# A change to a kernel

A Trainium2 kernel in raw Bass. Each change is traced through the code before it is run; then its result is given, and at the end why.

## The inputs

From the reference program:

~~~python
D_MODEL = 1024
BATCH = 1
SEQ = 256
DEPTH = 2
DEC_BATCH = 8
DEC_SEQ = 4
PAST_LEN = 256
PAGE_SIZE = 128
HEAD_DIM = 64
H_A = 8
H_B = 8
MIX_W_EVEN = (H_A + H_B) * HEAD_DIM
DIL_PATTERNS = ((128, 1), (512, 4), (2048, 16))
WINDOW_MAX = 2048
DIL_Q_BLOCK = 64
SB_Q_BLOCK = 128
SB_BIAS_INIT = -6.0
H_C = 4
DK_C = 128
DV_C = 128
H_D = 16
P_D = 64
N_D = 64
G_D = 4
D_INNER_D = H_D * P_D
CONV_W = 4
CONV_DIM = D_INNER_D + 2 * G_D * N_D
MIX_W_ODD = H_C * DV_C + D_INNER_D
IN_W_ODD = 2 * H_C * DK_C + 2 * H_C * DV_C + D_INNER_D + CONV_DIM + H_D
CHUNK = 64
D_FF = 2816
N_EXPERTS = 8
TOP_K = 2
D_FF_E = 3584
N_EVEN = (DEPTH + 1) // 2
N_ODD = DEPTH // 2
EPS = 1e-6
kernel_name = 'hybrid_dilated_stickbreak_hgrn2_mamba2_step'
~~~

The reference program's inputs, by name, type and shape:

~~~text
x_prompt: float32 [1, 256, 1024]
x_sample: float32 [8, 4, 1024]
cache_win_k: float32 [8, 1, 256, 8, 64]
cache_win_v: float32 [8, 1, 256, 8, 64]
cache_sb_k: float32 [20, 1, 128, 8, 64]
cache_sb_v: float32 [20, 1, 128, 8, 64]
page_table: int32 [8, 2]
state_hgrn: float32 [8, 1, 4, 128, 128]
state_ssm: float32 [8, 1, 16, 64, 64]
state_conv: float32 [8, 1, 3, 1536]
norm_mix_even: float32 [1, 1024]
w_in_even: float32 [1, 1024, 3072]
w_out_even: float32 [1, 1024, 1024]
sb_bias: float32 [1, 8]
norm_ffn_even: float32 [1, 1024]
w1_ffn: float32 [1, 1024, 2816]
w3_ffn: float32 [1, 1024, 2816]
w2_ffn: float32 [1, 2816, 1024]
norm_mix_odd: float32 [1, 1024]
w_in_odd: float32 [1, 1024, 4624]
hgrn_lb_logits: float32 [2, 512]
hgrn_gain: float32 [1, 512]
conv_w: float32 [1, 4, 1536]
conv_b: float32 [1, 1536]
dt_bias: float32 [1, 16]
a_log: float32 [1, 16]
d_skip: float32 [1, 16]
ssm_gain: float32 [1, 1024]
w_out_odd: float32 [1, 1536, 1024]
norm_ffn_odd: float32 [1, 1024]
w_router: float32 [1, 1024, 8]
we1: float32 [1, 8, 1024, 3584]
we3: float32 [1, 8, 1024, 3584]
we2: float32 [1, 8, 3584, 1024]
norm_final: float32 [1024]
~~~

## The kernel

This version passes the check below. Parts that the changes do not touch are left out, as marked.

~~~python
from contextlib import ExitStack, nullcontext
import concourse.bass as bass
import numpy as np
from concourse import mybir
F32 = mybir.dt.float32
F32R = mybir.dt.float32r
I32 = mybir.dt.int32
ALU = mybir.AluOpType
ACT = mybir.ActivationFunctionType
AX = mybir.AxisListType.X
P = 128
D = 1024
DC = D // P
TP = 256
NB, NT = 8, 4
TS = NB * NT
# ... lines 17 to 26 left out
HM = 16
# ... lines 28 to 96 left out
    core = {k: np.asarray(v, np.float32) for k, v in c.items()}
# ... lines 98 to 110 left out
    al, on = [], []
# ... lines 112 to 131 left out
    at, out = 0, {}
# ... lines 133 to 136 left out
class Count:
    def __init__(self, sem):
        self.sem, self.total, self.base = sem, 0, 0
    def up(self, by=1):
        self.total += by
        return self.sem, by
    def at(self, n):
        assert self.base + n > 0
        return self.sem, self.base + n
    def all(self):
        return self.sem, self.total
class Kernel:
# ... lines 149 to 157 left out
        self.core = self.sb(ctx, "core", [P, self.core_n])
# ... lines 159 to 175 left out
    def count(self, name):
        if name not in self.counts:
            self.counts[name] = Count(self.ctx.enter_context(self.nc.semaphore(name)))
        return self.counts[name]
# ... lines 180 to 186 left out
    def const(self, name):
        a, b = self.core_at[name]
        return self.core[:, a:b]
# ... lines 190 to 204 left out
    def slot(self, n, how, width):
        flat = self.ring[:, n % EARLY_SLOTS, :]
        if how == "cols":
            return flat[:, 0:DC * width].rearrange("p (k n) -> p k n", k=DC)
        if how == "rows":
            return flat[:, 0:width * D].rearrange("p (k n) -> p k n", k=width)
        return flat.rearrange("p (k w n) -> p k w n", k=DC, w=2)
# ... lines 212 to 228 left out
class LateNorm:
# ... lines 230 to 256 left out
    def sum(self, pe, bank):
        pe.wait_ge(*self.folded.at(3))
        pe.matmul(self.k.ps[:, bank, 0:T], self.k.const("ones"), self.k.act[:, 0, :], start=True, stop=True).then_inc(*self.summed.up())
# ... lines 260 to 302 left out
        at = slice(2 * n, 2 * n + 2)
# ... lines 304 to 367 left out
    def products(self, pe, out, h, cols, rows, x, first, last, source=None, lo_at=None):
# ... lines 369 to 381 left out
class RouterHead:
# ... lines 383 to 396 left out
        at = k.core_at["ssd_past"][0]
# ... lines 398 to 479 left out
    def choose(self, dve):
        k, lg, gt, eq, chosen = self.k, self.lg, self.gt, self.eq, self.chosen
        def then(ins):
            ins.then_inc(*self.step.up())
            dve.wait_ge(*self.step.all())
        dve.wait_ge(*self.step.all())
# ... lines 486 to 498 left out
def gemm_rows(k, tag, first, total, x, source=None, norm=None, head=None, weights=None, hidden=None, late=None, within=None):
# ... lines 500 to 502 left out
    last = len(halves) - 1
    with ExitStack() as s:
# ... lines 505 to 512 left out
        with k.stage(within) as block:
# ... lines 514 to 568 left out
            def _(dve):
# ... lines 570 to 590 left out
                for m in range(DC):
                    dve.wait_ge(*half_done.at(last + m + 1))
# ... lines 593 to 600 left out
def stage_load_qkv(k, qkv, keys, bias, bias8, pages):
# ... lines 602 to 606 left out
    with ExitStack() as s:
# ... lines 608 to 617 left out
        with k.stage() as block:
# ... lines 619 to 640 left out
            def _(pe):
# ... lines 642 to 652 left out
                ident = k.const("ident")
                pe.wait_ge(*vec_in.at(16))
                pe.transpose(k.ps[:, 0, 0:NVEC], rows[0:NVEC, :], ident[0:NVEC, 0:NVEC]).then_inc(*vec_ready.up())
# ... lines 656 to 747 left out
def stage_attention(k, qkv, v_tokens, k_tokens, keys, soft0, prob, x, own, bias, bias8, pages):
# ... lines 749 to 752 left out
    with ExitStack() as s:
# ... lines 754 to 769 left out
        scored, taken, z_ready, exped, shifted, weighed, turned, copied, mixed, out = (k.count(n) for n in (
# ... lines 771 to 778 left out
        act_step, dve_step, v_stored = k.count("act_step"), k.count("dve_step"), k.count("stored")
# ... lines 780 to 786 left out
        with k.stage() as block:
            @block.sync
            def _(sp):
# ... lines 790 to 816 left out
                sp.wait_ge(*pages_in.all())
# ... lines 818 to 827 left out
            def _(pe):
                ident = k.const("ident")
# ... lines 830 to 952 left out
                pe.wait_ge(*k.count("tables_in").all())
                pe.wait_ge(*bias_in.all())
# ... lines 955 to 1007 left out
            def _(dve):
                def then(ins, sig=dve_step):
                    ins.then_inc(*sig.up())
                    dve.wait_ge(*sig.all())
# ... lines 1012 to 1043 left out
                def end_weights(i):
# ... lines 1045 to 1054 left out
                    dve.tensor_tensor(zz, zz, pp, ALU.subtract).then_inc(*shifted.up())
# ... lines 1056 to 1060 left out
                def place(u):
                    if u >= UNITS:
                        return
                    for r in range(2):
# ... lines 1065 to 1067 left out
                        dve.tensor_copy(dst, src.rearrange("p c (b t) -> p c b t", t=NT)).then_inc(*placed.up())
# ... lines 1069 to 1095 left out
                def take_turned_s(u):
                    dve.wait_ge(*turned_s.at(u + 1))
                    dve.tensor_copy(probTs[:, 0:2, :], k.ps[:, 7, 0:2 * P].rearrange("p (j n) -> p j n", j=2)).then_inc(*dve_step.up())
# ... lines 1099 to 1121 left out
                dve.wait_ge(*k.count("tables_in").all())
# ... lines 1123 to 1192 left out
            def _(act):
                def then(ins, sig=act_step):
                    ins.then_inc(*sig.up())
                    act.wait_ge(*sig.all())
# ... lines 1197 to 1223 left out
                def exps(i):
# ... lines 1225 to 1236 left out
                    else:
                        ss = soft[i % 2][:, :, 0:W]
                        if i >= first_new_key + 2:
                            act.wait_ge(*shifted.at(i - first_new_key - 1))
# ... lines 1241 to 1243 left out
                def stick(i):
                    if i < N_STEPS and steps[i][0] == 1:
                        W = P * (steps[i][1] + 1)
                        act.wait_ge(*shifted.at(i - first_new_key + 1))
# ... lines 1248 to 1396 left out
        self.rounded, self.rest, self.before = k.count("rounded"), k.count("rest"), 0
# ... lines 1398 to 1483 left out
    hidden.before = FC - 1
# ... lines 1485 to 1488 left out
def stage_in_odd(k, norm, weights, proj, conv_in, conv_in_s, dt, xc, hg, dta, par):
# ... lines 1490 to 1499 left out
    old, decay, last = dta["old"], dta["decay"], dta["last"]
    par_in, raw_ready, log_ready, a_ready, dt_done, sums, ended, diffed = (k.count("d_" + n) for n in (
        "par_in", "raw", "log", "a", "dt", "sums", "ended", "diff"))
    act_step, dve_step = k.count("act_step"), k.count("dve_step")
    acum, wend = dta["acum"], dta["wend"]
# ... lines 1505 to 1512 left out
    with ExitStack() as s:
# ... lines 1514 to 1516 left out
        with k.stage() as block:
# ... lines 1518 to 1525 left out
            def _(sp):
# ... lines 1527 to 1529 left out
                for n in range(2):
                    sp.dma_start(dta["skip"][64 * n:64 * n + 64, :], by_pair[n].broadcast_to([64, 8]), allow_slow_non_contiguous=True).then_inc(*par_in.up(16))
# ... lines 1532 to 1575 left out
            def leave(dve, p):
# ... lines 1577 to 1579 left out
                if m < DT:
                    by_sample = [v[:, TP:T].rearrange("p (b t) -> p b t", t=NT) for v in (bank, rstd)]
                    dve.tensor_tensor(conv_in_s[:, m - X, :, 3:3 + NT], *by_sample, ALU.mult).then_inc(*placed.up())
# ... lines 1583 to 1585 left out
            def _(act):
                def then(ins):
                    ins.then_inc(*act_step.up())
                    act.wait_ge(*act_step.all())
# ... lines 1590 to 1595 left out
                def extra(g):
# ... lines 1597 to 1617 left out
                    if g == 12:
                        act.wait_ge(*diffed.at(2))
                        act.activation(wend[:, :], wend[:, :], ACT.Exp).then_inc(*ended.up())
# ... lines 1621 to 1645 left out
            def _(dve):
                def then(ins, sig=dve_step):
                    ins.then_inc(*sig.up())
                    dve.wait_ge(*sig.all())
                def conv(c0):
                    for j in range(1, 4):
                        for c in (c0, c0 + 1):
                            if j == 1:
                                dve.wait_ge(*first_tap.at(c + 1))
                            else:
                                dve.wait_ge(dve_step.sem, dve_step.total - (0 if j == 3 and c > c0 else 1))
                            dve.scalar_tensor_tensor(outp(c), conv_in[:, c, j:j + TP], w(j, c), outp(c), ALU.mult, ALU.add)\
                               .then_inc(*(tapped if j == 3 else dve_step).up())
# ... lines 1659 to 1661 left out
                def extra(g):
# ... lines 1663 to 1704 left out
                    if g == 12:
                        dve.wait_ge(*sigmoids.at(2))
                        then(dve.tensor_tensor(f, f, wide(rest), ALU.mult))
                        dve.tensor_tensor(f, f, wide(low), ALU.add).then_inc(*dve_step.up())
                        dve.tensor_tensor(keep, keep, wide(rest), ALU.mult).then_inc(*dve_step.up())
                    if g == 14:
                        await_chunks(dve, range(Q, Q + 4))
                        dve.wait_ge(*dve_step.all())
                        dve.tensor_tensor(hg["q"], proj[:, Q:Q + 4, :], f, ALU.mult).then_inc(*dve_step.up())
# ... lines 1714 to 1716 left out
                    if g == 15:
                        dve.tensor_copy(last[:, :, 0:3], conv_in[:, :, TP:TP + 3]).then_inc(*dve_step.up())
                        dve.tensor_copy(last[:, :, 3:27].rearrange("p c (b r) -> p c b r", r=3), conv_in_s[:, :, :, NT:NT + 3])\
                           .then_inc(*dve_step.up())
# ... lines 1721 to 1743 left out
def stage_hgrn(k, proj, hg, mixed_out, dt, dta, par):
    q, v, gate = proj[:, Q:Q + 4, :], proj[:, V:V + 4, :], proj[:, G:G + 4, :]
    k0, q0, decay = hg["k"], hg["q"], dta["decay"]
    dtt, at_s, last = dta["tok"], dta["tok_s"], dta["last"]
# ... lines 1748 to 1750 left out
    written, small_in = k.count("vals_in").all(), k.count("keys_in2")
    dve_step = k.count("dve_step")
    with ExitStack() as s:
# ... lines 1754 to 1764 left out
        vbd = k.sb(s, "v_by_sample", [P, NB, P])
        from_state = k.sb(s, "y_from_state", [P, P])
        k.sb(s, "room_for_decays", [P, 896 - 8 * 64 - TS])
        state = k.sb(s, "hgrn_state", [P, NB, 4, P])
# ... lines 1769 to 1773 left out
        n_ = {x: k.count(x) for x in names}
# ... lines 1775 to 1796 left out
        by_head = lambda x: x.rearrange("p (c t) -> p c t", c=4)
# ... lines 1798 to 1802 left out
        with k.stage() as block:
            @block.sync
            def _(sp):
                sp.dma_start(state[:, :, :, :].rearrange("p b c v -> p (b c) v"),
# ... lines 1807 to 1810 left out
                heads = dta["rows_s_dram"].ap().rearrange("(J q u) t -> q J u t", J=2, q=4)
# ... lines 1812 to 1814 left out
                for u in range(2):
                    sp.dma_start(dta["ebc"][64 * u:64 * u + 64, :, :], heads[u].unsqueeze(0).broadcast_to([64, 8, TS])).then_inc(*small_in.up(16))
                dta["rows_s_in"] = small_in.all()
                for dst, src in zip(ssm_parts(dta["ssm"]), ssm_dram_parts(k.ins["state_ssm"])):
                    sp.dma_start(dst, src).then_inc(*k.count("late_in").up(16))
                dta["ssm_in"] = k.count("late_in").all()
# ... lines 1821 to 1823 left out
                def store_states(eng, hf):
                    eng.dma_start(k.outs[11][4 * hf:4 * hf + 4].rearrange("b a c k v -> k (b a c) v"),
                                  state[:, 4 * hf:4 * hf + 4, :, :].rearrange("p b c v -> p (b c) v")).then_inc(*n_["stored"].up(16))
                sp.wait_ge(*n_["state_new"].at(4))
                store_states(sp, 0)
                def store_rest(eng):
                    store_states(eng, 1)
                    eng.dma_start(k.outs[10][0, 0].rearrange("c k v -> k c v"), statep).then_inc(*last_stored.up(16))
                    dta["states_stored"], dta["last_stored"] = n_["stored"].all(), last_stored.all()
                dta["store_rest"] = store_rest
            @block.vector
            def _(dve):
                def then(ins, sig=dve_step):
                    ins.then_inc(*sig.up())
                    dve.wait_ge(*sig.all())
# ... lines 1839 to 1852 left out
                def gather(l):
                    dve.wait_ge(*dotted(l, 1))
                    mask = k.const("level")[:, 64 * l + 64:64 * l + 128].bitcast(I32)
                    if l <= 1:
                        dve.copy_predicated(att_s[:, :], k.const("level_samples")[:, TS * l + TS:TS * l + 2 * TS].bitcast(I32),
                                            k.ps[:, samples_bank(l), 0:TS]).then_inc(*dve_step.up())
                    then(dve.copy_predicated(att64[:, :, :], mask.unsqueeze(1).broadcast_to([P, 8, 64]), blocks_of(bank_of(l))), n_["level_in"])
                def new_state(i):
                    hf, c = i // 4, i % 4
                    dve.wait_ge(*n_["state_dot"].at(i + 1))
                    if i >= 4:
                        at = state[:, 4 * hf:4 * hf + 4, c, :]
                        dve.wait_ge(*n_["scaled"].at(i - 3))
                        dve.tensor_tensor(at, at, k.ps[:, SIDE[i], :].rearrange("p (b v) -> p b v", b=4), ALU.add).then_inc(*n_["state_new"].up())
                        return
                    for b in range(4 * hf, 4 * hf + 4):
                        last = TP // 4 + b
                        ins = dve.scalar_tensor_tensor(state[:, b, c, :], state[:, b, c, :], decay[4][:, c, last:last + 1],
# ... lines 1871 to 1881 left out
                dve.tensor_tensor(att_s[:, :], k.ps[:, 7, 0:TS], k.const("level_samples")[:, 0:TS], ALU.mult).then_inc(*dve_step.up())
                then(dve.tensor_tensor(att64[:, :, :], blocks_of(5), k.const("level")[:, 0:64].unsqueeze(1).broadcast_to([P, 8, 64]), ALU.mult),
                     n_["level_in"])
                dve.wait_ge(*dve_step.all())
# ... lines 1886 to 1893 left out
                rp, rss = by_head(prompt_of(rs)), by_head(sample_of(rs))
# ... lines 1895 to 1906 left out
                dve.tensor_tensor(out[:, :, TP:T], by_head(k.ps[:, 2, 0:P]), rss, ALU.mult).then_inc(*n_["out"].up())
# ... lines 1908 to 1913 left out
            def _(act):
# ... lines 1915 to 1934 left out
                def scale_state(i):
                    hf, c = i // 4, i % 4
                    for b in range(4 * hf, 4 * hf + 4):
                        at = TP // 4 + b
                        ins = act.mul(state[:, b, c, :], state[:, b, c, :], decay[4][:, c, at:at + 1])
# ... lines 1940 to 1951 left out
                own = q_own[:, :, :].rearrange("p c (b u) -> p c b u", u=TS + NT)[:, :, :, 0:NT]
                act.copy(own, ql[:, :, TP:T].rearrange("p c (b t) -> p c b t", t=NT)).then_inc(*n_["qe_done"].up())
                take_last(0)
                act.wait_ge(*n_["tokens_copied"].at(3))
                for b in range(NB):
                    ins = act.mul(vbd[:, b, :], vs[:, :], k.const("batch_of")[:, b:b + 1])
# ... lines 1958 to 1978 left out
                act.copy(dtt[:, :, :], k.ps[:, 5, 0:96].rearrange("p (i n) -> p i n", i=2)).then_inc(*dt_copied.up())
                for w in range(4):
                    r = slice(TS * w, TS * w + TS)
                    act.copy(at_s[r, :, :, :], k.ps[r, 5, 96:144].rearrange("p (m J q u) -> p q m J u", m=3, J=2, q=4)[:, w]).then_inc(*dt_copied.up())
# ... lines 1983 to 1995 left out
            def _(pe):
                ident = k.const("ident")
# ... lines 1998 to 2011 left out
                def turn_samples(bank, x):
                    for c in range(4):
                        mm = pe.matmul(k.ps[TS * c:TS * c + TS, bank, 0:P], x[:, c, TP:T], ident, start=True, stop=True, skip_group_check=True)
                    return mm
                def turn_tokens(bank, x, i):
                    for c in range(4):
                        mm = pe.transpose(k.ps[:, bank, P * c:P * c + P], tile(x, c, i), ident)
# ... lines 2019 to 2064 left out
                def turn_last(n):
                    for c in range(4):
                        mm = pe.transpose(k.ps[0:27, (2, 5, 2)[n], P * c:P * c + P], last[:, 4 * n + c, :], ident)
# ... lines 2068 to 2088 left out
                for b in range(NB):
                    for c in range(4):
                        mm = pe.matmul(k.ps[TS * c:TS * c + TS, 7, 0:P], q_own[:, c, TS * b:TS * b + TS], state[:, b, c, :],
                                       start=b == 0, stop=b == NB - 1, skip_group_check=True)
# ... lines 2093 to 2098 left out
                for m, src in enumerate((dta["acum"], dt, dta["wend"])):
                    for i in range(2):
                        pe.transpose(k.ps[:, 5, 48 * i + 16 * m:48 * i + 16 * m + 16], src[:, P * i:P * i + P], ident[0:HM, 0:HM])
                    for w in range(4):
                        mm = pe.matmul(k.ps[TS * w:TS * w + TS, 5, 96 + 16 * m:112 + 16 * m], src[:, TP:T], ident[0:HM, 0:HM], start=True, stop=True,
# ... lines 2104 to 2112 left out
                def sum_squares(n):
# ... lines 2114 to 2117 left out
                    pe.matmul(k.ps[:, SUM[n], 0:src.shape[1]], k.const("ones"), src, start=True, stop=True).then_inc(*n_["sum"].up())
# ... lines 2119 to 2129 left out
                pe.matmul(k.ps[:, 2, 0:P], from_state[:, :], ident, start=False, stop=True).then_inc(*n_["y_dot"].up())
# ... lines 2131 to 2144 left out
def ssm_parts(x):
    y = x[:, :, :, :].rearrange("p b (J w v) n -> p b J w v n", w=2, v=2)
    return [y[:, :, :, w, v, :].rearrange("p b J n -> p (b J) n") for v in range(2) for w in range(2)]
def ssm_dram_parts(x):
    y = x.rearrange("b a (J v w u) p n -> v w (u p) (b a J) n", v=2, w=2, u=2)
    return [y[v, w] for v in range(2) for w in range(2)]
def load_rows(k, sp, dta, n):
# ... lines 2152 to 2154 left out
    dta["rows_in"].append(landed.all())
def stage_ssd(k, proj, xc, dta, mixed_out, source):
    dtt, at_s, rows, rows_s, ebc = (dta[x] for x in ("tok", "tok_s", "rows", "rows_s", "ebc"))
    first_out = 4
    dve_step = k.count("dve_step")
    with ExitStack() as s:
        by_skip = k.sb(s, "diagonals_of_skip", [P, 8, P])
        xt = k.sb(s, "x_tokens", [P, 2, D])
        xs = k.sb(s, "x_samples", [P, 2, 2, P])
# ... lines 2164 to 2169 left out
        bs = k.sb(s, "b_samples", [P, 2, 64])
        xw = k.sb(s, "x_weighted", [P, 2, D])
        bbd = k.sb(s, "b_by_sample", [P, 2, NB, 64])
        statep = k.sb(s, "ssm_state_p", [P, 8, 64])
        state = dta["ssm"]
        act_flat = k.act[:, :, :].rearrange("p c t -> p (c t)")
        own_n = NB * (2 * TS + NT) + TS
        c_own = act_flat[:, 0:2 * own_n].rearrange("p (g n) -> p g n", g=2)
        ys, inter = (act_flat[:, 2 * own_n + 8 * TS * i:2 * own_n + 8 * TS * i + 8 * TS].rearrange("p (j t) -> p j t", j=8) for i in range(2))
        y_tok = act_flat[:, 2 * own_n + 16 * TS:2 * own_n + 16 * TS + 2 * P].rearrange("p (w n) -> p w n", w=2)
        spare = proj[:, 0:16, :].rearrange("p c t -> p (c t)")
        stT = spare[:, 0:4096].rearrange("p (b q n) -> p b q n", b=NB, q=4)
        names = ("tokens_turned", "cb_dot", "cb_copied", "diff", "exp", "scores", "y_dot", "y_taken",
# ... lines 2183 to 2191 stand in the diff
        quarter = lambda q: slice(TS * q, TS * q + TS)
        SUM_BANKS, STATE_BANKS = (4, 7, 4, 7), (0, 1, 2, 3, 5, 6, 0, 1)
        with k.stage() as block:
            @block.sync
            def _(sp):
                dta["store_rest"](sp)
                for n in range(2):
                    sp.wait_ge(*n_["diff"].at(2 * n + 2))
                    load_rows(k, sp, dta, 2 + n)
                sp.wait_ge(*n_["statep"].at(1))
                sp.dma_start(k.outs[12][0, 0].rearrange("(j u) p n -> (u p) j n", u=2), statep[:, :, :]).then_inc(*k.count("kv_stored").up(16))
                dta["statep_stored"] = k.count("kv_stored").all()
                def store_states(eng):
                    for src, dst in zip(ssm_parts(state), ssm_dram_parts(k.outs[13])):
                        eng.dma_start(dst, src).then_inc(*n_["stored"].up(16))
                    eng.wait_ge(*n_["stored"].all())
                source.store_states = store_states
            @block.tensor
            def _(pe):
                ident = k.const("ident")
                def y_prompt(j):
# ... lines 2213 to 2218 left out
                    if j == 0:
                        pe.wait_ge(*skip_made.at(1))
                    pe.matmul(k.ps[:, bank, 0:TP], by_skip[:, j, :], xc[:, j, 0:TP], start=True, stop=False, skip_group_check=True)
                    for u in range(2):
                        pe.matmul(k.ps[half(u), bank, 0:TP], xt[:, 0, half(2 * j + u)], m[:, u, 0:TP], start=False, stop=False, skip_group_check=True)
                    for u in range(2):
                        mm = pe.matmul(k.ps[half(u), bank, P:TP], xt[:, 1, half(2 * j + u)], m[:, u, TP:TP + P], start=False, stop=True,
                                       skip_group_check=True)
                    mm.then_inc(*n_["y_dot"].up())
                def turn_x(n):
                    for c in range(4):
                        mm = pe.transpose(k.ps[:, n, P * c:P * c + P], xc[:, 4 * (n % 2) + c, P * (n // 2):P * (n // 2) + P], ident)
# ... lines 2231 to 2235 left out
                def turn_states(b):
                    if b == 0:
                        pe.wait_ge(*dta["ssm_in"])
                        pe.wait_ge(*x_taken.at(5))
# ... lines 2240 to 2243 left out
                    for q in range(4):
                        mm = pe.transpose(k.ps[:, b % 4, P * q:P * q + P], state[:, b, 2 * q:2 * q + 2, :].rearrange("p v n -> p (v n)"), ident)
                    mm.then_inc(*n_["st_turned"].up())
                def state_samples(i):
                    if i == 0:
                        pe.wait_ge(*n_["by_sample"].at(1))
                        pe.wait_ge(*n_["xw"].at(3))
# ... lines 2251 to 2256 left out
                    pe.matmul(k.ps[:, STATE_BANKS[i], :], xs[r, 1, i // 4, :], bbd[r, i // 4, :, :], start=True, stop=True)\
                      .then_inc(*n_["state_dot"].up())
                def sum_squares(g):
# ... lines 2260 to 2266 left out
                    for u in range(2):
                        mm = pe.matmul(k.ps[:, SUM_BANKS[g], 0:T], k.const("ones"), dta["sq"][:, 2 * g + u, :], start=u == 0, stop=u == 1)
# ... lines 2269 to 2277 left out
                pe.wait_ge(*x_taken.at(1))
                for j in range(8):
                    mm = pe.matmul(k.ps[quarter(j % 4), 0, P * (j // 4):P * (j // 4) + P], xc[:, j, TP:T], ident, start=True, stop=True,
# ... lines 2281 to 2283 left out
                pe.wait_ge(*x_taken.at(3))
                for j in range(8):
                    mm = pe.matmul(k.ps[quarter(j % 4), 1, P * (j // 4):P * (j // 4) + P], xc[:, 8 + j // 4, TP:T], ident, start=True, stop=True,
                                   skip_group_check=True)
                mm.then_inc(*n_["tokens_turned"].up())
                for i in range(2):
                    for c in range(2):
                        mm = pe.transpose(k.ps[:, 2, 256 * i + P * c:256 * i + P * c + P], xc[:, 8 + c, P * i:P * i + P], ident)
                mm.then_inc(*n_["tokens_turned"].up())
                pe.wait_ge(*x_taken.at(4))
                for q in range(4):
                    for J in range(2):
                        r = half(q // 2)
                        mm = pe.matmul(k.ps[quarter(q), 3 + q // 2, TS * J:TS * J + TS], xc[r, 8 + J, TP:T], xc[r, 10 + J, TP:T], start=True, stop=True,
# ... lines 2298 to 2307 left out
                pe.wait_ge(*n_["xw"].at(2))
                for j in range(8):
                    for i in range(2):
                        mm = pe.matmul(k.ps[:, 7, 64 * j:64 * j + 64], xw[:, i, P * j:P * j + P], bt[:, i, half(j // 2)],
# ... lines 2312 to 2316 left out
                for b in range(NB):
                    for g in range(2):
                        mm = pe.matmul(k.ps[half(g), 4, 0:TP], c_own[:, g, 2 * TS * b:2 * TS * b + 2 * TS],
                                       stT[:, b, 2 * g:2 * g + 2, :].rearrange("p q n -> p (q n)"), start=b == 0, stop=b == NB - 1, skip_group_check=True)
# ... lines 2321 to 2324 left out
                for w in range(2):
                    mm = pe.transpose(k.ps[:, 0, P * w:P * w + P], y_tok[:, w, :], ident)
                mm.then_inc(*n_["inter_dot"].up())
                pe.wait_ge(*scores_s.at(1))
                for J in range(2):
                    for u in range(2):
                        for q in range(4):
                            mm = pe.matmul(k.ps[half(u), 1 + q, TS * J:TS * J + TS], xs[quarter(q), 0, J, half(u)], decs[quarter(q), J, u, :],
# ... lines 2333 to 2346 left out
                sum_squares(3)
                pe.wait_ge(*n_["state_new"].at(5))
                k.warm(pe, 5, 1)
            @block.vector
            def _(dve):
                def then(ins, sig=dve_step):
                    ins.then_inc(*sig.up())
                    dve.wait_ge(*sig.all())
                def score(j):
                    m = dec[j % 4]
                    dve.wait_ge(*n_["exp"].at(j + 1))
                    dve.tensor_tensor(m[:, :, :], m[:, :, :], gm[:, j // 2, :].unsqueeze(1).broadcast_to([P, 2, 384]), ALU.mult)\
                       .then_inc(*n_["scores"].up())
                def take(j):
# ... lines 2361 to 2377 stand in the diff
                    i, u = n // 2, n % 2
                    dve.wait_ge(*n_["tokens_turned"].at(nth))
                    dt = dtt[:, i, 16 + 8 * u:24 + 8 * u].unsqueeze(2).broadcast_to([P, 8, 64])
                    dve.tensor_tensor(by_head(xt[:, i, 512 * u:512 * u + 512]), by_head(k.ps[:, n, :]), dt, ALU.mult).then_inc(*x_taken.up())
# ... lines 2382 to 2389 stand in the diff
                dve.wait_ge(*n_["cb_copied"].at(1))
                score(0)
                take_cb(1)
                take_x(1, 3)
                take_x(3, 4)
                take_cb(2)
                take_cb(3)
                score(1)
                dve.wait_ge(*n_["tokens_turned"].at(5))
                dts = at_s[:, 1, :, :].rearrange("p J u -> p (J u)").unsqueeze(2).broadcast_to([P, 4, 64])
                dve.tensor_tensor(by_head(xs[:, 0, :, :].rearrange("p J n -> p (J n)")), by_head(k.ps[:, 0, 0:TP]), dts, ALU.mult).then_inc(*x_taken.up())
                dve.wait_ge(*dta["last_stored"])
                take(0)
                dve.wait_ge(*n_["cb_dot"].at(5))
                for n in range(2):
                    r = half(n)
                    dve.tensor_tensor(gms[r, :, :], k.ps[r, 3 + n, 0:2 * TS].rearrange("p (J t) -> p J t", J=2),
                                      k.const("ssd_past_s")[r, :].unsqueeze(1).broadcast_to([64, 2, TS]), ALU.mult).then_inc(*n_["cb_copied"].up())
                dve.wait_ge(*n_["cb_copied"].at(4))
                score(2)
                take(1)
                dve.wait_ge(*n_["zeroed"].at(1))
                for par in range(2):
                    r, step = half(par), 2 * TS + NT
                    dve.tensor_copy(c_own[r, :, TS * par:TS * par + NB * step].rearrange("p g (b z) -> p g b z", b=NB)[:, :, :, 0:NT],
# ... lines 2415 to 2427 stand in the diff
                take(3)
                source.take_pair(dve, 0)
                score(5)
                dve.wait_ge(*exp_s.at(1))
# ... lines 2432 to 2447 stand in the diff
                dve.wait_ge(*y_dot_s.at(1))
                by_q = lambda x: x[:, :, :].rearrange("p (J q) t -> p q J t", q=4)
                then(dve.tensor_tensor(by_q(inter), by_q(inter), k.ps[:, 1:5, 0:2 * TS].rearrange("p q (J t) -> p q J t", J=2), ALU.add), ys_done)
# ... lines 2451 to 2466 stand in the diff
                    d = dec[j % 4]
                    if j % 2 == 0:
                        act.wait_ge(*dta["rows_in"][j // 2])
                    if j >= 4:
                        act.wait_ge(*n_["y_dot"].at(j - 3))
                    for u in range(2):
                        h = 2 * j + u
                        row = rows[:, j // 2 % 2, h % 4, :]
                        act.activation(d[:, u, 0:TP], row, ACT.Relu, scale=-1.0, bias=dtt[:, 0, h:h + 1])
                        ins = act.activation(d[:, u, TP:TP + P], row[:, P:TP], ACT.Relu, scale=-1.0, bias=dtt[:, 1, h:h + 1])
                    ins.then_inc(*n_["diff"].up())
                    act.wait_ge(*n_["diff"].at(j + 1))
                    act.activation(d[:, :, :], d[:, :, :], ACT.Exp, scale=-1.0).then_inc(*n_["exp"].up())
                def take_states(b):
                    act.wait_ge(*n_["st_turned"].at(b + 1))
# ... lines 2482 to 2495 left out
                act.wait_ge(*dta["states_stored"])
                decay(2)
                act.wait_ge(*n_["tokens_turned"].at(6))
                for n in range(2):
                    r = half(n)
                    act.copy(bs[r, :, :], k.ps[r, 1, 0:256].rearrange("p (J z) -> p J z", J=2)[:, :, half(n)]).then_inc(*b_taken.up())
# ... lines 2502 to 2509 left out
                for J in range(2):
                    for u in range(2):
                        ins = act.activation(decs[:, J, u, :], rows_s[:, J, u, :], ACT.Relu, scale=-1.0, bias=at_s[:, 0, J, u:u + 1])
                ins.then_inc(*diff_s.up())
                act.activation(ebc[:, :, :], ebc[:, :, :], ACT.Exp).then_inc(*n_["ebc_exp"].up())
# ... lines 2515 to 2523 left out
                for b in range(NB):
                    ins = act.mul(bbd[:, :, b, :], bs[:, :, :], k.const("batch_of")[:, b:b + 1])
# ... lines 2526 to 2536 left out
                for p in range(EARLY_PIECES):
                    at = slice(256 * p, 256 * p + 256)
                    act.copy(source.first_hi[:, :, at], k.slot(35, "rows", 4)[:, 0:2, at]).then_inc(*k.count("hi_done").up())
# ... lines 2540 to 2552 left out
    at = r % DOWN_SLOTS
# ... lines 2554 to 2560 left out
def stage_experts(k, moe, head, within):
# ... lines 2562 to 2564 left out
    I = ITEMS
    raw, table, pick = (moe[x] for x in ("raw", "table", "pick"))
    lg, chosen, sums = head.lg, head.chosen, head.sums
    with ExitStack() as s:
# ... lines 2569 to 2610 left out
        vals_in, rows_in, added, squared, ready, rooted, done, stored = (k.count(x) for x in (
            "vals_in", "rows_in", "residual_added", "squared", "mean", "root", "normed", "stored"))
        copied, averaged, inverted, exp_in, exped, ranked, counted, slotted, found = (k.count(x) for x in (
            "copied", "scaled", "weighed", "diff", "exped", "ranked", "past_placed", "slotted", "found"))
        half_x, tabled, xn_made, dve_step = (k.count(x) for x in ("placed", "taps", "tokens_copied", "dve_step"))
# ... lines 2616 to 2625 left out
        with k.stage(within) as block:
            xn_in = stored.at(48)
            @block.sync
            def _(sp):
# ... lines 2630 to 2664 left out
                last = n_before_last(sp)
                with sp.Fori(1, last) as i:
# ... lines 2667 to 2676 left out
                ups(last, e, range(UP_SLOTS, UP))
                downs(last, e, range(DOWN))
                sp.wait_ge(y_stored, last * 48)
                take_rows(0, first, vals_in)
                sp.wait_ge(up_used, last * UP + (UP + 1))
# ... lines 2682 to 2688 left out
            def _(pool):
# ... lines 2690 to 2695 left out
                last = n_before_last(pool)
                with pool.Fori(0, last) as i:
# ... lines 2698 to 2712 left out
            def _(pe):
# ... lines 2714 to 2729 left out
                def count():
                    for i in range(3):
                        mm = pe.matmul(k.ps[:, 7, T + 32:T + 32 + NE], k.const("ones"), chosen[:, i, :], start=i == 0, stop=i == 2)
                    mm.then_inc(*counted.up())
# ... lines 2734 to 2774 left out
                def spread_homes():
                    pe.wait_ge(*diagonal.at(2))
                    for i, (_, n) in enumerate(TILES):
                        mm = pe.matmul(homes_of(i), k.const("ones")[0:n, :], at_slot[0:n, :, i, 0:n], start=i != 1, stop=True, skip_group_check=True)
                    mm.then_inc(*spread.up())
                def combine():
                    pe.wait_ge(*own_made.at(6))
                    pe.wait_ge(y_copied, last + 1)
                    pe.wait_ge(item_taken, last + 2)
# ... lines 2784 to 2792 left out
                pe.matmul(ranks[:, :, :], k.const("before"), chosen[:, :, :], start=True, stop=False, skip_group_check=True)
                pe.matmul(ranks[:, 1:3, :], k.const("ones"), chosen[:, 0:1, :].broadcast_to([P, 2, NE]), start=False, stop=False, skip_group_check=True)
                pe.matmul(ranks[:, 2, :], k.const("ones"), chosen[:, 1, :], start=False, stop=True, skip_group_check=True).then_inc(*ranked.up())
# ... lines 2796 to 2811 left out
                last = n_before_last(pe)
                with pe.Fori(NE - 2, last) as i:
                    item(i)
                item(last)
                combine()
            @block.vector
            def _(dve):
# ... lines 2819 to 2822 left out
                def then(ins, sig=dve_step):
                    ins.then_inc(*sig.up())
                    dve.wait_ge(*sig.all())
                dve.memset(cum[:, 0:1], 0.0).then_inc(*dve_step.up())
                ones = k.ones_wide[:, 0:CAP]
                dve.tensor_tensor_scan(slots[:, :], ones, ones, 0.0, ALU.mult, ALU.add).then_inc(*dve_step.up())
# ... lines 2829 to 2859 left out
                dve.scalar_tensor_tensor(spot[:, 0, :, :], rank[:, :, :], -FAR, chosen[:, :, :], ALU.add, ALU.mult).then_inc(*dve_step.up())
                then(dve.scalar_tensor_tensor(spot[:, 1, :, :], rank[:, :, :], 1.0, chosen[:, :, :], ALU.add, ALU.mult))
                dve.tensor_reduce(home[:, 0, :], spot[:, 0, :, :], AX, ALU.min).then_inc(*dve_step.up())
                then(dve.tensor_reduce(home[:, 1, :], spot[:, 1, :, :], AX, ALU.max))
                edge = k.const("group_edge").rearrange("p (u n) -> p u n", u=2).unsqueeze(2).broadcast_to([P, 2, 3, GROUPS + 1])
# ... lines 2865 to 2867 left out
                slot = k.const("group_slot").rearrange("p (u n) -> p u n", u=2).unsqueeze(2).broadcast_to([P, 2, 3, P])
                dve.tensor_tensor(at_slot[:, :, :, :], n_past[:, :, :].unsqueeze(3).broadcast_to([P, 2, 3, P]), slot, ALU.is_equal)\
                   .then_inc(*dve_step.up())
                then(dve.tensor_tensor(at_group[:, :, :, :], past[:, :, :, 0:GROUPS], past[:, :, :, 1:GROUPS + 1], ALU.subtract))
                row = k.const("token_row").rearrange("p (u i) -> p u i", u=2).unsqueeze(3).broadcast_to([P, 2, 3, GROUPS])
                dve.tensor_tensor(token_home[:, :, :, 0:GROUPS], at_group[:, :, :, :], row, ALU.mult).then_inc(*dve_step.up())
                row = k.const("home_row").rearrange("p (u i) -> p u i", u=2).unsqueeze(3).broadcast_to([P, 2, 3, GROUPS])
                then(dve.tensor_tensor(token_home[:, :, :, GROUPS:2 * GROUPS], at_group[:, :, :, :], row, ALU.mult))
                dve.wait_ge(*dve_step.all())
                then(dve.tensor_tensor(over[:, :, :], cum[:, 1:NE + 1].unsqueeze(1).broadcast_to([P, I, NE]),
                                       k.const("items").unsqueeze(2).broadcast_to([P, I, NE]), ALU.is_le), slotted)
                then(dve.tensor_reduce(ids[:, 0:I], over[:, :, :], AX, ALU.add))
                dve.tensor_copy(ids[:, I:I + 1], cum[:, NE:NE + 1]).then_inc(*dve_step.up())
# ... lines 2881 to 2900 left out
                then(dve.tensor_scalar(pick[:, :], k.ps[:, 7, 64:64 + GROUPS], k.const("quarter"), None, ALU.add))
                homes = k.ps[:, 7, 64 + GROUPS:64 + 2 * GROUPS]
                then(dve.scalar_tensor_tensor(unused[:, :], homes, 0.0, k.const("unused_row"), ALU.is_equal, ALU.mult))
                then(dve.scalar_tensor_tensor(moe["home"][:, :], homes, k.const("quarter_less"), unused[:, :], ALU.add, ALU.max))
                ident = k.const("ident").unsqueeze(1).broadcast_to([P, 3, P])
                dve.tensor_tensor(at_slot[:, 0, :, :], ident, home[:, 1, :].unsqueeze(2).broadcast_to([P, 3, P]), ALU.mult).then_inc(*diagonal.up())
                dve.tensor_tensor(at_slot[:, 1, :, :], ident, moe["gate"][:, 1, :].unsqueeze(2).broadcast_to([P, 3, P]), ALU.mult).then_inc(*diagonal.up())
                then(dve.scalar_tensor_tensor(own_slot[:, :], cum[:, NE:NE + 1].broadcast_to([P, 3]), float(CAP), k.const("own_slot"), ALU.mult, ALU.add))
                dve.wait_ge(*spread.at(1))
                dve.tensor_copy(gate_of[:, 0:2 * P].rearrange("p (i t) -> p i t", i=2), both_of[:, 1]).then_inc(*dve_step.up())
# ... lines 2911 to 2927 left out
                last = n_before_last(dve)
# ... lines 2929 to 2969 left out
            def _(act):
# ... lines 2971 to 2997 left out
                last = n_before_last(act)
# ... lines 2999 to 3021 left out
def program(nc, ins, outs, core, attn):
    with ExitStack() as ctx:
        k = Kernel(nc, ctx, ins, outs, core, attn)
        with ExitStack() as early:
# ... lines 3026 to 3063 left out
            with ExitStack() as s:
# ... lines 3065 to 3068 left out
                dt, acum, wend = (flat[0:HM, n * T:n * T + T] for n in (36, 37, 38))
# ... lines 3070 to 3072 left out
                       "skip": k.sb(s, "skip", [P, 8]), "sq": k.act, "tok_s": k.sb(s, "dt_samples", [P, 3, 2, 2]), "rows_in": [],
# ... lines 3074 to 3084 left out
                dta["ebc"] = k.sb(s, "ebc", [P, 8, TS])
# ... lines 3086 to 3125 left out
    core, attn = shape_constants()
# ... lines 3127 to 3139 left out
~~~

## The check

Each version is built for the chip and then run in the instruction-level simulator with its race detector on. The run must end, and the outputs must be finite and agree with the reference within bounds. A version can fail by a data race, a semaphore race, a deadlock, NaN or inf, wrong values, a read of memory that it has not written, or a refusal by the build. The simulator fills memory that was never written with NaN and refuses most reads of bytes that still belong to an earlier tile.

## Change 1, to the kernel above

~~~diff
--- before.py
+++ after.py
@@ -2183,9 +2183,11 @@
                  "st_turned", "st_copied", "ebc_exp", "inter_dot", "inter_tok", "inter_taken", "zeroed", "placed", "xw", "by_sample",
                  "state_dot", "state_new", "statep", "stored", "scaled", "sq", "sum", "root", "out")
         n_ = {x: k.count(x) for x in names}
-        skip_made = k.count("taps")
+        skip_made, state_decayed = k.count("taps"), k.count("shifted")
         x_taken, b_taken, st_copied_late = k.count("tokens_copied"), k.count("odd_tokens_copied"), k.count("copied")
         diff_s, exp_s, scores_s, y_dot_s, ys_done = (k.count(x) for x in ("shifted_s", "exped_s", "scored_s", "mixed_s", "out_s"))
+        def by_head(x):
+            return x.rearrange("p (h n) -> p h n", n=64)
         def slot(j):
             return 4 * (j // 4) + 2 * (j % 2) + (j // 2) % 2
         half = lambda n: slice(64 * n, 64 * n + 64)
@@ -2361,17 +2363,12 @@
                     y = mixed_out[:, first_out + j, 0:TP]
                     dve.wait_ge(*n_["y_dot"].at(j + 1))
                     dve.tensor_tensor(y, k.ps[:, 5 + j % 2, 0:TP], proj[:, Z + j, 0:TP], ALU.mult).then_inc(*n_["y_taken"].up())
-                def by_head(x):
-                    return x.rearrange("p (h n) -> p h n", n=64)
-                def decay_state(j):
-                    at = state[:, :, slot(j), :]
-                    last = ebc[:, j, NT - 1:TS:NT].unsqueeze(2).broadcast_to([P, NB, 64])
-                    dve.tensor_tensor(at, at, last, ALU.mult).then_inc(*dve_step.up())
                 def take_states(b):
                     dve.wait_ge(*n_["st_turned"].at(b + 1))
                     dve.tensor_copy(stT[:, b, :, :], k.ps[:, b % 4, :].rearrange("p (q n) -> p q n", q=4)).then_inc(*st_copied_late.up())
                 def new_state(i):
                     at = state[:, :, slot(i), :]
+                    dve.wait_ge(*state_decayed.at(i + 1))
                     dve.wait_ge(*n_["state_dot"].at(i + 2))
                     dve.tensor_tensor(at, at, k.ps[:, STATE_BANKS[i], :].rearrange("p (b n) -> p b n", b=NB), ALU.add).then_inc(*n_["state_new"].up())
                 def take_x(n, nth):
@@ -2382,8 +2379,6 @@
                 def take_cb(g):
                     dve.wait_ge(*n_["cb_dot"].at(g + 1))
                     dve.tensor_tensor(gm[:, g, :], k.ps[:, 4 + g, 0:384], k.const("ssd_past"), ALU.mult).then_inc(*n_["cb_copied"].up())
-                dve.tensor_tensor(by_skip[:, :, :], k.const("ident").unsqueeze(1).broadcast_to([P, 8, P]),
-                                  dta["skip"][:, :].unsqueeze(2).broadcast_to([P, 8, P]), ALU.mult).then_inc(*skip_made.up())
                 take_x(0, 1)
                 take_x(2, 2)
                 take_cb(0)
@@ -2415,13 +2410,6 @@
                                     xc[r, 10:12, TP:T].rearrange("p g (b t) -> p g b t", t=NT)).then_inc(*n_["placed"].up())
                 score(3)
                 take(2)
-                dve.wait_ge(*x_taken.at(5))
-                wend = at_s[:, 2, :, :].rearrange("p J u -> p (J u)").unsqueeze(2).broadcast_to([P, 4, 64])
-                for i in range(2):
-                    w = dtt[:, i, 32:48].unsqueeze(2).broadcast_to([P, HM, 64])
-                    dve.tensor_tensor(by_head(xw[:, i, :]), by_head(xt[:, i, :]), w, ALU.mult).then_inc(*n_["xw"].up())
-                dve.tensor_tensor(by_head(xs[:, 1, :, :].rearrange("p J n -> p (J n)")), by_head(xs[:, 0, :, :].rearrange("p J n -> p (J n)")), wend,
-                                  ALU.mult).then_inc(*n_["xw"].up())
                 for b in range(4, 8):
                     take_states(b)
                 score(4)
@@ -2432,16 +2420,13 @@
                 dve.wait_ge(*n_["cb_copied"].at(6))
                 dve.tensor_tensor(decs[:, :, :, :], decs[:, :, :, :], gms[:, :, :].unsqueeze(2).broadcast_to([P, 2, 2, TS]), ALU.mult)\
                    .then_inc(*scores_s.up())
-                dve.wait_ge(*n_["st_turned"].at(NB))
-                dve.wait_ge(*n_["ebc_exp"].at(1))
-                for j in range(5):
-                    decay_state(j)
                 take(4)
                 source.take_pair(dve, 1)
                 score(6)
                 take(5)
                 score(7)
                 dve.wait_ge(*n_["inter_dot"].at(1))
+                dve.wait_ge(*n_["ebc_exp"].at(1))
                 by_jj = lambda x: x[:, :, :].rearrange("p (z w) t -> p w z t", w=2)
                 then(dve.tensor_tensor(by_jj(inter), k.ps[:, 0, 0:TP].rearrange("p (w z t) -> p w z t", w=2, t=TS), by_jj(ebc), ALU.mult))
                 dve.tensor_tensor(ys[:, :, :], xc[:, 0:8, TP:T], dta["skip"][:, :].unsqueeze(2).broadcast_to([P, 8, TS]), ALU.mult).then_inc(*dve_step.up())
@@ -2451,16 +2436,29 @@
                 then(dve.tensor_tensor(ys[:, :, :], ys[:, :, :], inter[:, :, :], ALU.add))
                 dve.tensor_tensor(mixed_out[:, first_out:first_out + 8, TP:T], ys[:, :, :], proj[:, Z:Z + 8, TP:T], ALU.mult).then_inc(*n_["scaled"].up())
                 take(6)
-                decay_state(5)
                 take(7)
-                decay_state(6)
-                decay_state(7)
-                dve.wait_ge(*dve_step.all())
                 for i in range(8):
                     new_state(i)
             @block.gpsimd
             def _(pool):
+                pool.tensor_tensor(by_skip[:, :, :], k.const("ident").unsqueeze(1).broadcast_to([P, 8, P]),
+                                   dta["skip"][:, :].unsqueeze(2).broadcast_to([P, 8, P]), ALU.mult).then_inc(*skip_made.up())
                 pool.memset(c_own[:, :, :], 0.0).then_inc(*n_["zeroed"].up())
+                pool.wait_ge(*dta["states_stored"])
+                pool.wait_ge(*x_taken.at(4))
+                for i in range(2):
+                    w = dtt[:, i, 32:48].unsqueeze(2).broadcast_to([P, HM, 64])
+                    pool.tensor_tensor(by_head(xw[:, i, :]), by_head(xt[:, i, :]), w, ALU.mult).then_inc(*n_["xw"].up())
+                pool.wait_ge(*x_taken.at(5))
+                wend = at_s[:, 2, :, :].rearrange("p J u -> p (J u)").unsqueeze(2).broadcast_to([P, 4, 64])
+                pool.tensor_tensor(by_head(xs[:, 1, :, :].rearrange("p J n -> p (J n)")), by_head(xs[:, 0, :, :].rearrange("p J n -> p (J n)")), wend,
+                                   ALU.mult).then_inc(*n_["xw"].up())
+                pool.wait_ge(*n_["st_turned"].at(NB))
+                pool.wait_ge(*n_["ebc_exp"].at(1))
+                for j in range(8):
+                    at = state[:, :, slot(j), :]
+                    last = ebc[:, j, NT - 1:TS:NT].unsqueeze(2).broadcast_to([P, NB, 64])
+                    pool.tensor_tensor(at, at, last, ALU.mult).then_inc(*state_decayed.up())
             @block.scalar
             def _(act):
                 def decay(j):
~~~

### Trace

1. The diff in order.
   - Names: adds `state_decayed = k.count("shifted")` and moves `by_head` to stage level.
   - DVE helpers: drops `decay_state`; `new_state(i)` gains `state_decayed.at(i + 1)`.
   - DVE start: drops the `by_skip` product.
   - After `take(2)`: drops the wait `x_taken.at(5)` and the three `xw` products (`xw[:,0]`, `xw[:,1]`, `xs[:,1]`).
   - Before `take(4)`: drops waits `st_turned.at(8)` and `ebc_exp.at(1)` and five decays. `ebc_exp.at(1)` returns after the `inter_dot` wait.
   - End: drops decays 5..7 and `dve_step.all()`.
   - GpSimd: gains `by_skip`, the three `xw` products and eight decays, with waits on `states_stored`, `x_taken`, `st_turned` and `ebc_exp`.

2. Legality. The GpSimd operands are `by_skip`, the core constants, `skip`, `dtt`, `xt`, `xw`, `xs`, `at_s`, `state` and `ebc`. No operand is `k.ps`, so the Trainium skill's PSUM rule (GpSimd has no PSUM access) is kept. Shapes: [P,8,128]; [P,16,64] from 1024 columns; [P,4,64] from 256; [P,8,64] for `state[:, :, slot(j), :]` against `ebc[:, j, 3:32:4]`, 8 values broadcast to 64. All match.

3. `by_skip`. PE waits `skip_made.at(1)` before `by_skip[:, j, :]` at j=0. One GpSimd increment replaces one DVE increment. `skip` was loaded in an earlier stage, and the DVE product also had no wait in front of it. `skip_made` is bound to the same counter as before, with one increment printed. The memset of `c_own` now runs second on GpSimd; DVE still waits `zeroed.at(1)`. No circular wait, since the first product waits for nothing.

4. Is `xt` complete when `xw` reads it? The DVE increments of `x_taken` are `take_x(0,1)`, `take_x(2,2)`, `take_x(1,3)`, `take_x(3,4)`, then `xs[:,0]` as the fifth. n=0,2 fill i=0,1 with u=0; n=1,3 fill i=0,1... by `i = n // 2, u = n % 2`: n=0 is (0,0), n=2 is (1,0), n=1 is (0,1), n=3 is (1,1). All four quarters are written by value 4, and GpSimd waits for 4. The `xs[:,1]` product waits for 5, which covers `xs[:,0]`. `dtt` and `at_s` were written by ACT in the preceding stage.

5. Can `xw` land on bytes still being stored? `store_rest` issues the second half of `hgrn_state` from this stage. GpSimd waits `dta["states_stored"]`, set while the sync block is traced, before the gpsimd block. The tuple is the same one ACT waits for before `decay(2)`. The other transfer, `statep` of the hgrn stage, has its own `last_stored`; DVE used to pass it before `xw` and GpSimd does not. DVE's wait stands directly before `take(0)`, whose first write is `mixed_out`. The place of that old `statep` is in left-out lines, so an overlap with `xw` is not shown. This remains a small uncertainty.

6. Does an earlier `xw` let PE overwrite a bank too soon? PE waits `xw.at(2)` and then writes bank 7, last read by `take_cb(3)` at `4 + g` = 7. GpSimd's `x_taken.at(4)` precedes `take_cb(3)` on DVE, so `xw.at(2)` alone no longer implies the bank is free. In the passing code, DVE's `take(2)` waited `y_dot.at(3)` before making `xw`, so `y_prompt(2)` must stand before PE's `xw` wait, or that code would have deadlocked. `y_prompt(2)` consumes `dec[2]` from `score(2)`, and DVE issues `score(2)` after `cb_copied.at(4)`, which counts `take_cb(3)`. Its PE wait is left out, but the operand needs it. Bank 7 is free by that chain.

7. What else did the old `xw` carry to PE? `bt`, written by ACT, is read in the same matmul group. Waits around it (2298 to 2316) are left out, and a `b_taken` counter exists. `turn_states` reuses banks 1 and 2, which ACT reads for the B copies, so a wait for those copies belongs there. Nothing printed shows a gap. `state_samples` waits `xw.at(3)` and `by_sample.at(1)`, and value 3 is the `xs[:,1]` product. The GpSimd products complete per core, but the semaphore rises only when all eight cores are done, as the Trainium skill's GPSIMD page states.

8. The same page warns that consecutive Pool instructions do not synchronise different cores. Does one GpSimd product read another's output? `xw` and `xs[:,1]` read DVE's output; the decays touch distinct `slot(j)`. slot(0..7) = 0,2,1,3,4,6,5,7, each once. No such read exists.

9. The decays. PE reads `state` in `turn_states(0..7)` after `ssm_in`; GpSimd waits `st_turned.at(8)`, so both load and transposes are over before the first overwrite. `ebc_exp.at(1)` covers ACT's in-place Exp. j=0 raises `state_decayed` to 1, j=4 to 5, j=7 to 8; `new_state(0)` waits 1, `new_state(4)` 5, `new_state(7)` 8, each on the same slot. The printed names tuple does not hold "shifted", and its attention users are in another stage; `.at` adds the stage base, as for the other counters.

10. DVE's removed waits. `take_states(7)` itself waits `st_turned.at(8)`. The `ebc` read in `by_jj(ebc)` has its wait restored ahead of it. The removed `dve_step.all()` guarded the decays, now guarded by `state_decayed`. The `inter`/`ys` steps keep their `then` waits or left-out neighbours unchanged. The removed `x_taken.at(5)` served only `xt` and `xs` reads that left DVE.

11. Cycles. GpSimd waits for stores (issued first by SP), for DVE's `x_taken`, for PE's `st_turned` and ACT's `ebc_exp`. PE's `xw.at(2)` needs only DVE's early work and the stores, less than before. DVE waits for decays only at the end, where PE's transposes are past. No cycle appears.

12. Weighing: the riskiest new access is the early `xw` write with the bank-7 matmul behind it. `states_stored` closes the first against `hgrn_state`, and the `cb_copied.at(4)` to `score(2)` to `y_prompt(2)` chain closes the second. The left-out place of the old `statep` and the left-out `bt` wait leave some doubt. The forecast is a pass.

Verdict before the run: it passes the check (chance of passing: 82 in 100).

### Result

The version passed the check. It also gave the right result on a Trainium2 chip.

## Why change 1 passed

A near version failed with a data race:

~~~text
RaceCondition: Single-core race (core 0)
WRITE(x_weighted) without proper synchronization with prior op READ(hgrn_state) that updates stored to 80, but this WRITE only waited on stored >= 64. The prior op is SDMA packets on HWDGE queue of SP (qSPDynamicHW) engines 0,1,2,3,4,5,6,7,8,9,10,11,12,13,14,15 (#135 on engine 0).
Prior Instruction I-6666 :  SP DMACopy wait:S[state_new]>=4 out=[dt.float32@out_11_dram_set:[[128, 128], [16384, 16], [1, 128]]] in=[dt.float32@hgrn_state_set:[[4096, 128], [128, 16], [1, 128]]] queue=qSPDynamicHW mode=Copy oob_is_err=True cce_op=AluOpType.bypass single_packet=False ant_dge_precooked=True  update:S[stored]+=16
[cut]
~~~

From that version to this one:

~~~diff
--- before.py
+++ after.py
@@ -2445,4 +2445,5 @@
                                    dta["skip"][:, :].unsqueeze(2).broadcast_to([P, 8, P]), ALU.mult).then_inc(*skip_made.up())
                 pool.memset(c_own[:, :, :], 0.0).then_inc(*n_["zeroed"].up())
+                pool.wait_ge(*dta["states_stored"])
                 pool.wait_ge(*x_taken.at(4))
                 for i in range(2):
~~~

The easiest break was the early write of `xw`. `x_weighted` can lie on bytes of `hgrn_state`, which SP is still storing: the near version's message pairs WRITE(x_weighted) with the READ(hgrn_state) by I-6666, which raises `stored` to 80, while the write had waited only for 64. The attached wait `state_new>=4` makes I-6666 likely `store_states(sp, 0)`.

`pool.wait_ge(*dta["states_stored"])`, the only differing line, precedes the `xw` products. `store_rest` records `n_["stored"].all()` after the second half's store, so the wait covers both halves. `x_taken.at(4)` says nothing about stores.

In the passing kernel DVE was covered indirectly. ACT waits `dta["states_stored"]` before `decay(2)`, and `score(2)`, which waits for `exp.at(3)`, preceded `xw` on DVE. Moving `xw` to GpSimd behind `x_taken.at(4)` lost that chain.

The deciding rule, from the message and the DMA skill page: a buffer being read by a DMA is free after that DMA's full completion count has been waited for.

The decays hold through `st_turned.at(NB)`, `ebc_exp.at(1)` and `state_decayed.at(i + 1)`.

The trace in hindsight. The forecast was right. Step 5 decided it by tying `xw` to the `states_stored` wait. Step 5 named only the second half's store, whereas the message's instruction is likely the first half's, and the wait covers both. It also missed what protected DVE before: `decay(2)` on ACT, then `score(2)`. Steps 6 and 7 rested partly on left-out PE waits, and step 5 on the unseen place of the old `statep`. The passing run shows no race in the simulator from those three doubts; it names no line that closes them.

To carry over. When products move to another engine's queue, list the indirect waits the old queue carried, here ACT's store wait reached through `score(2)`, and check that the new queue waits for every DMA still reading the bytes it writes.
